# A change to a kernel

A Trainium2 kernel in Tile. Each change is traced through the code before it is run; then its result is given, and at the end why.

## The inputs

From the reference program:

~~~python
D_MODEL = 4096
BATCH = 1
SEQ = 256
DEPTH = 1
H_A = 16
QK_NOPE = 128
QK_ROPE = 64
QK_DIM_A = QK_NOPE + QK_ROPE
V_DIM_A = 128
Q_LORA = 1024
KV_LORA = 512
ROPE_THETA = 10000.0
H_B = 16
HEAD_DIM_B = 128
IDX_HEADS = 32
IDX_DIM = 64
TOPK_MAX = 256
N_BUCKETS = 32
MAX_DISTANCE = 128
Q_BLOCK = 128
EPS = 1e-6
WIDTH_A = H_A * V_DIM_A
WIDTH_B = H_B * HEAD_DIM_B
COL_SIZES = [
    Q_LORA,
    KV_LORA,
    QK_ROPE,
    H_B * HEAD_DIM_B,
    HEAD_DIM_B,
    HEAD_DIM_B,
    IDX_HEADS * IDX_DIM,
    IDX_DIM,
    IDX_HEADS,
    WIDTH_A,
    WIDTH_B,
    D_MODEL,
    D_MODEL,
]
IN_COLS = int(sum(COL_SIZES))
SPLIT_POINTS = [int(v) for v in np.cumsum(COL_SIZES)[:-1]]
kernel_name = "hybrid_mla_dsa_gated_merge"
_drawn_inputs = setup_inputs
def setup_inputs(seed: int = 0) -> dict:
    key = jax.random.key(seed)
    ks = jax.random.split(key, 20)
    f32 = jnp.float32
    nrm = lambda k, shape, fan: jax.random.normal(k, shape, f32) * (fan ** -0.5)
    gain = lambda k, n: 1.0 + 0.05 * jax.random.normal(k, (n,), f32)
    x = jax.random.normal(ks[0], (BATCH, SEQ, D_MODEL), f32)
    offset = jax.random.randint(ks[1], (BATCH, 1), 0, 1024, dtype=jnp.int32)
    positions = offset + jnp.arange(SEQ, dtype=jnp.int32)[None, :]
    return {
        "x": x,
        "positions": positions,
        "g_pre": gain(ks[2], D_MODEL),
        "w_in": nrm(ks[3], (D_MODEL, IN_COLS), D_MODEL),
        "g_q_lat": gain(ks[4], Q_LORA),
        "g_kv_lat": gain(ks[5], KV_LORA),
        "w_uq": nrm(ks[6], (Q_LORA, H_A * QK_DIM_A), Q_LORA),
        "w_ukv": nrm(ks[7], (KV_LORA, H_A * (QK_NOPE + V_DIM_A)), KV_LORA),
        "g_qn_a": gain(ks[8], QK_DIM_A),
        "g_kn_a": gain(ks[9], QK_DIM_A),
        "g_qn_b": gain(ks[10], HEAD_DIM_B),
        "g_kn_b": gain(ks[11], HEAD_DIM_B),
        "t5_bias": 0.5 * jax.random.normal(ks[12], (N_BUCKETS, H_B), f32),
        "p_a": nrm(ks[13], (WIDTH_A, D_MODEL), WIDTH_A),
        "p_b": nrm(ks[14], (WIDTH_B, D_MODEL), WIDTH_B),
        "w_o": nrm(ks[15], (D_MODEL, D_MODEL), D_MODEL),
    }
def setup_inputs(seed=0):
    import zlib
    import numpy as np
    out = dict(_drawn_inputs(seed))
    spreads = {}
    factors = {'g_pre': 3.266,
     'g_q_lat': 8.0,
     'g_kv_lat': 8.0,
     'g_qn_a': 8.0,
     'g_kn_a': 8.0,
     'g_qn_b': 8.0,
     'g_kn_b': 8.0,
     't5_bias': 3.109}
    for name, (base, spread) in spreads.items():
        noise = np.random.default_rng([zlib.crc32(name.encode()), seed]).standard_normal(out[name].shape)
        drawn = base * np.exp(spread * noise) if base else spread * noise
        out[name] = __import__('jax').numpy.asarray(drawn.astype(out[name].dtype))
    for name, factor in factors.items():
        out[name] = (out[name] * factor).astype(out[name].dtype)
    return out
~~~

## The kernel

This version passes the check below. Parts that the changes do not touch are left out, as marked.

~~~python
from collections import deque
from contextlib import ExitStack
import concourse.bass as bass
import concourse.tile as tile
from concourse import mybir
from concourse._compat import with_exitstack
from concourse.masks import make_identity
F32 = mybir.dt.float32
F32R = mybir.dt.float32r
BF16 = mybir.dt.bfloat16
I32 = mybir.dt.int32
AF = mybir.ActivationFunctionType
# ... lines 13 to 15 left out
P = 128
S = 256
D = 4096
KT = D // P
# ... lines 20 to 29 left out
C_GA, C_GB, C_MA, C_MB = 6048, 8096, 10144, 14240
@with_exitstack
def kernel_body(ctx: ExitStack, tc: tile.TileContext, x, positions, g_pre, w_in, g_q_lat,
                               g_kv_lat, w_uq, w_ukv, g_qn_a, g_kn_a, g_qn_b, g_kn_b, t5_bias, p_a, p_b,
                               w_o, cst, out):
    nc = tc.nc
    xf = x[0]
    of = out[0]
    cp = ctx.enter_context(tc.tile_pool(name="consts", bufs=1))
    ident = cp.tile([P, P], F32, name="ident")
    r = cp.tile([P, 2], F32, name="r")
    cp.tile([P, (-(nc.sbuf_base + 2 * 32 + P * 4) % 512) // 4], F32, name="fill")
    big = ctx.enter_context(tc.tile_pool(name="big", bufs=1))
    rp = ctx.enter_context(tc.tile_pool(name="fill2", bufs=1, side="right"))
    rp.tile([P, 120], F32, name="fill2")
    st_stack = ExitStack()
    st = st_stack.enter_context(tc.tile_pool(name="stream", bufs=1, side="right"))
    wk_stack = ExitStack()
    cq = wk_stack.enter_context(tc.tile_pool(name="consts2", bufs=1))
    ps_acc = ctx.enter_context(tc.tile_pool(name="ps_acc", bufs=2, space=PSUM))
    ps_tr = ctx.enter_context(tc.tile_pool(name="ps_tr", bufs=2, space=PSUM))
    ps_at = ctx.enter_context(tc.tile_pool(name="ps_at", bufs=2, space=PSUM))
# ... lines 52 to 58 stand in the diff
            self.eng, self.fixed, self.rate, self.credit = eng, fixed, rate, 0.0
        def __getattr__(self, name):
            fn = getattr(self.eng, name)
            def call(*args, **kw):
                out = args[0] if args else kw["out"]
                size = out
                if name in ("tensor_reduce",):
                    size = args[1] if len(args) > 1 else kw["in_"]
                n = 1
                for v in size.shape[1:]:
                    n *= v
                self.credit -= self.fixed + n * self.rate
                return fn(*args, **kw)
            return call
    dve = Meter(nc.vector, 0.07, 1.0 / 960)
    act = Meter(nc.scalar, 0.2, 1.0 / 1400)
    def copy_scaled(dst, src, scale=None):
        if scale is None:
            act.copy(dst, src)
        else:
            act.activation(dst, src, AF.Copy, scale=scale)
    def split(hi, lo, src, g=None):
        copy_scaled(hi, src, g)
        if g is None:
            dve.tensor_tensor(lo, src, hi.bitcast(F32), op=ALU.subtract)
        else:
            dve.scalar_tensor_tensor(lo, src, g, hi.bitcast(F32), op0=ALU.mult, op1=ALU.subtract)
# ... lines 86 to 89 left out
    def split_stacked(t, src):
        for e in range(2):
            own, other = slice(64 * e, 64 * e + 64), slice(64 - 64 * e, 128 - 64 * e)
            act.copy(t[e][own], src[own])
            dve.tensor_tensor(t[e][other], src[own], t[e][own].bitcast(F32), op=ALU.subtract)
    def flat(t):
        return t.rearrange("p a t -> p (a t)")
# ... lines 97 to 106 left out
    held = {"acc": 0, "nat": 0}
    LIMIT = {"nat": 3, "s": 2, "pth": 2, "qth": 2, "o": 2, "sq": 1, "mts": 2}
    def acquire(what):
        while held.get(what, 0) >= LIMIT[what]:
            yield
        held[what] = held.get(what, 0) + 1
# ... lines 113 to 115 left out
    def spawn(gen, ready=None, lane="prep", space=1):
        pending.append((gen, ready, lane, space))
    def step(g):
        try:
            next(g)
# ... lines 121 to 123 left out
    def tick(share=(1.4, 1.6)):
        clock["t"] += 1
        for p in list(pending) if not clock["stalled"] else ():
            gen, ready, lane, space = p
            if clock["t"] >= lanes.get(lane, 0) and (ready is None or ready()):
                pending.remove(p)
                active.append(gen)
# ... lines 131 to 134 left out
        for g in list(active):
# ... lines 136 to 138 left out
            if not step(g):
                active.remove(g)
    def idle():
        while len(active) > 1 or pending:
            yield
    def drain():
        while active or pending:
# ... lines 146 to 148 left out
    def stream(stat, w, segs, done, pre=None, each=None, now=True):
        spec = (stat, w, segs, done, pre, each)
# ... lines 151 to 154 left out
    LOOK_SPLIT, LOOK_LO, LOOK_DMA = 2, 2, 6
    def run_streams():
        units = plan
        raws, his, los = {}, {}, {}
        n = len(units)
        def dma(i):
            if i >= n or i in raws:
                return
            (_, w, segs, *_), u = units[i]
            raw = raws[i] = st.tile([P, 2, 512], F32, name="raw", bufs=4)
            for k0, k1 in ((0, 1), (1, 2)) if i == 0 else ((0, 2),):
                o = 0
                for c0, wd in segs:
                    nc.sync.dma_start(
                        raw[:, k0:k1, o:o + wd],
                        w[(u * 2 + k0) * P:(u * 2 + k1) * P, c0:c0 + wd].rearrange("(k p) c -> p k c", p=P))
# ... lines 171 to 173 left out
        def width(i):
            return sum(s[1] for s in units[i][0][2])
        def k_parts(i):
            return (slice(0, 1), slice(1, 2)) if i < 2 else (slice(0, 2),)
        def hi_part(i):
            if i >= n or i in his:
                return
            t = his[i] = st.tile([P, 2, 512], F32R, name="hi", bufs=LOOK_SPLIT + 1)
            for ks in k_parts(i):
                nc.scalar.copy(t[:, ks, :width(i)], raws[i][:, ks, :width(i)])
        def lo_part(i):
# ... lines 185 to 187 left out
            t = los[i] = st.tile([P, 2, 512], F32R, name="lo", bufs=LOOK_LO + 1)
            for ks in k_parts(i):
                nc.vector.tensor_tensor(t[:, ks, :wd], raws[i][:, ks, :wd], his[i][:, ks, :wd].bitcast(F32),
                                        op=ALU.subtract)
            raws[i] = None
# ... lines 193 to 199 left out
        h0 = his[0] = st.tile([P, 2, 512], F32R, name="hi", bufs=LOOK_SPLIT + 1)
        l0 = los[0] = st.tile([P, 2, 512], F32R, name="lo", bufs=LOOK_LO + 1)
        def load_g():
# ... lines 203 to 206 left out
            nc.vector.tensor_copy(h0[:, 0, :], raws[0][:, 0, :])
        x_half(0, load_g)
        nc.scalar.copy(h0[:, 1, :], raws[0][:, 1, :])
        for kk in range(2):
            nc.vector.tensor_tensor(l0[:, kk, :], raws[0][:, kk, :], h0[:, kk, :].bitcast(F32), op=ALU.subtract)
# ... lines 212 to 219 left out
        for i, (spec, u) in enumerate(units):
            stat, w, segs, done, pre, each = spec
            if u == 0:
                if pre is not None:
                    pre()
                while held["acc"] >= 2:
# ... lines 226 to 228 left out
                accs[id(spec)] = [acc[:, 0], acc[:, 1]], acc
            accm, acc = accs[id(spec)]
# ... lines 231 to 239 left out
            for kk in range(2):
                k = 2 * u + kk
                xh, xl = stat[1](k)
                if i == 0:
                    for m in range(2):
                        ms = slice(m * P, (m + 1) * P)
                        nc.tensor.matmul(accm[m][:, :wd], xh[:, ms], his[0][:, kk, :wd], start=k == 0, stop=False)
                        nc.tensor.matmul(accm[m][:, :wd], xl[:, ms], his[0][:, kk, :wd], start=False, stop=False)
# ... lines 248 to 251 left out
                    for m in range(2):
                        ms = slice(m * P, (m + 1) * P)
                        nc.tensor.matmul(accm[m][:, :wd], xh[:, ms], los[0][:, kk, :wd], start=False, stop=False)
                else:
                    for m in range(2):
                        ms = slice(m * P, (m + 1) * P)
                        mm3(accm[m][:, :wd], xh[:, ms], xl[:, ms], his[i][:, kk, :wd], los[i][:, kk, :wd],
                            k == 0, k == nk - 1)
                if kk == 0:
                    if each is not None:
# ... lines 262 to 264 left out
            if k == nk - 1:
                active.insert(0, done(acc))
    zeros = cq.tile([P, 512], BF16, name="zeros")
    nc.vector.memset(zeros, 0.0)
    busy_bank = ps_at.tile([P, 2, S], F32, name="at")
    def keep_busy(n):
        for _ in range(n):
            nc.tensor.matmul(flat(busy_bank), zeros[:, :P], zeros, start=True, stop=True)
# ... lines 273 to 280 left out
    def rsqrt_mean(dst, ssum, n, n_el):
        dve.tensor_scalar(dst, ssum, 1.0 / n, EPS, op0=ALU.mult, op1=ALU.add)
        nc.gpsimd.tensor_tensor(dst, dst, nhalf[:, :n_el], op=ALU.pow)
# ... lines 284 to 295 left out
    wk = wk_stack.enter_context(tc.tile_pool(name="work", bufs=1))
    b_stack = ExitStack()
    bp = b_stack.enter_context(tc.tile_pool(name="bpool", bufs=1))
# ... lines 299 to 306 left out
    def split_blocks(hi, lo, k0, tr, g0, between=None):
        if between is not None:
            between()
        for a in range(2):
            copy_scaled(hi[:, k0 + a, :], tr[:, a * S:(a + 1) * S], gcol(g0 + a))
        for a in range(2):
            dve.scalar_tensor_tensor(lo[:, k0 + a, :], tr[:, a * S:(a + 1) * S], gcol(g0 + a),
                                     hi[:, k0 + a, :].bitcast(F32), op0=ALU.mult, op1=ALU.subtract)
    xth, xtl = [], []
    for c in range(8):
        xth.append(big.tile([P, 4, S], F32R, name=f"h{c}"))
        xtl.append(big.tile([P, 4, S], F32R, name=f"l{c}"))
    stat_x = (KT, lambda k: (xth[k // 4][:, k % 4, :], xtl[k // 4][:, k % 4, :]))
    xnat = {}
    def x_dma(c, part=None):
# ... lines 322 to 325 left out
        b0, b1 = (0, 512) if part is None else (256 * part, 256 * part + 256)
# ... lines 327 to 357 left out
    def x_dma_consts():
        g2 = wk.tile([P, 2, S], F32, name="s", bufs=2)[:16, 0, :P]
        nc.gpsimd.dma_start(cst_sb, cst)
        nc.gpsimd.dma_start(g2[0:8, :], g_q_lat.rearrange("(k p) -> k p", p=P))
        nc.gpsimd.dma_start(g2[8:12, :], g_kv_lat.rearrange("(k p) -> k p", p=P))
        for i, g in ((12, g_qn_b), (13, g_kn_b), (14, g_qn_a), (15, g_kn_a)):
            nc.gpsimd.dma_start(g2[i:i + 1, :], g[None, 0:P])
# ... lines 365 to 369 left out
        for s4 in range(4):
# ... lines 371 to 374 left out
        def later():
# ... lines 376 to 445 left out
    def rope(dst, src, tab):
        tmp = wk.tile([P, 2, 2, 64], F32, name="ropetmp")
        if len(src.shape) == 3:
            tmp = tmp[:, :, 0, :]
            lo, hi = (slice(None), slice(None), slice(0, 32)), (slice(None), slice(None), slice(32, 64))
        else:
            lo = (slice(None), slice(None), slice(None), slice(0, 32))
            hi = (slice(None), slice(None), slice(None), slice(32, 64))
# ... lines 454 to 456 left out
        dve.tensor_tensor(dst, dst, tmp, op=ALU.add)
    def prep_rope():
        ang = bp.tile([P, 2, 32], F32, name="ang")
        t1 = bp.tile([P, 2, 32], F32, name="rt1")
        t2 = bp.tile([P, 2, 32], F32, name="rt2")
        sn = bp.tile([P, 2, 32], F32, name="sn")
        cs = bp.tile([P, 2, 32], F32, name="cs")
# ... lines 464 to 473 left out
        act.activation(t2, ang, AF.Sin, bias=zero1, scale=0.5)
        act.activation(cs, t1, AF.Sin, bias=zero1)
        yield
        dve.scalar_tensor_tensor(sn, t2, 2.0, cs, op0=ALU.mult, op1=ALU.mult)
        dve.scalar_tensor_tensor(t1, t2, -2.0, t2, op0=ALU.mult, op1=ALU.mult)
        dve.tensor_scalar(cs, t1, 1.0, None, op0=ALU.add)
        for m in range(2):
            for gi, tab, reps in ((0, rope_q, 2), (1, rope_k, 1)):
                g1, g2 = grot[:, gi, 0:32], grot[:, gi, 32:64]
# ... lines 483 to 492 left out
    def t5():
# ... lines 494 to 514 left out
        for g4 in range(16):
# ... lines 516 to 525 left out
            for m in range(2):
                dst = bias[:, m].rearrange("p h (b g) -> p b h g", b=4)
# ... lines 528 to 533 left out
    def evac(acc, width, scale):
        dst = yield from get_nat()
# ... lines 536 to 552 left out
        lg = ps_at.tile([P, 2, S], F32, name="at")
# ... lines 554 to 567 left out
    def done_qi(j):
        def done(acc):
# ... lines 570 to 585 left out
    def topk():
        yield
        for _ in range(TOPK // 8):
# ... lines 589 to 593 left out
        dve.tensor_scalar(score, score, -2.0e38, NEG, op0=ALU.is_gt, op1=ALU.mult)
        dve.tensor_tensor(score, score, cm, op=ALU.add)
        for h4 in range(4):
            for m in range(2):
                yield
                dst = bias[:, m, h4 * 4:(h4 + 1) * 4, :]
                dve.tensor_tensor(dst, dst, score[:, m, None, :].to_broadcast([P, 4, S]), op=ALU.add)
            state["masked"] = h4
    def softmax_pv(s, nmx, sign, vh, vl, o_dst):
# ... lines 603 to 608 left out
        for m in range(2):
            dve.tensor_scalar(s[:, m, :], s[:, m, :], sm[:, m:m + 1], None, op0=ALU.mult)
# ... lines 611 to 615 left out
        split(flat(ph), flat(pl), transpose4(lambda sc, m: s[:, m, sc * P:(sc + 1) * P]))
# ... lines 617 to 619 left out
        pv = ps_at.tile([P, 2, S], F32, name="at")
        for sc in range(2):
            mm3(pv[:, 0, :], vh[:, sc, :], vl[:, sc, :], ph[:, sc, :], pl[:, sc, :], sc == 0, sc == 1)
        release("pth")
        act.copy(o_dst, pv[:, 0, :])
# ... lines 625 to 630 left out
    def b_prep(qn, cell, j):
# ... lines 632 to 635 left out
        dve.tensor_reduce(rq, sq.rearrange("p m (h d) -> p m h d", d=P), axis=AX.X, op=ALU.add)
# ... lines 637 to 640 left out
        for hp in range(2):
            yield from acquire("qth")
            qh, ql = q_pair_tiles()
            split(flat(qh), flat(ql), transpose4(lambda a, m: qn[:, m, (hp * 2 + a) * P:(hp * 2 + a + 1) * P]),
                  gcol(G_QB))
            if hp == 0:
                dve.tensor_scalar(rq, rq, P ** -0.5, None, op0=ALU.mult)
# ... lines 648 to 652 left out
    def b_head(cell, j, hh):
# ... lines 654 to 659 left out
        lg = ps_at.tile([P, 2, S], F32, name="at")
        for m in range(2):
            ms = slice(m * P, (m + 1) * P)
# ... lines 663 to 666 left out
        for m in range(2):
            dve.scalar_tensor_tensor(s[:, m, :], lg[:, m, :], cell["rq"][:, m, hh:hh + 1], bias[:, m, h, :],
                                           op0=ALU.mult, op1=ALU.add)
# ... lines 670 to 676 left out
    def done_qb(j):
        def done(acc):
# ... lines 679 to 683 left out
            for hh in range(4):
                spawn(b_head(cell, j, hh), lane="head", space=3,
                      ready=lambda hh=hh: hh // 2 in cell and state.get("masked", -1) == 3)
            yield
        return done
    def chunk_qb(j):
        stream(stat_x, w_in, [(C_QB + 512 * j, 512)], done_qb(j))
    def gate(br, j, now=True):
        c0 = (C_GA if br == "a" else C_GB) + 512 * j
        def post(sg):
            gos = []
            for hp in range(2):
# ... lines 696 to 698 left out
                gos.append(go)
            yield
            yield
            for hp in range(2):
# ... lines 703 to 709 left out
                dve.tensor_tensor(go, tr, o, op=ALU.mult)
                h0 = 4 * j + 2 * hp
                nc.gpsimd.dma_start(go_d[0 if br == "a" else 1][:, h0:h0 + 2, :], go)
# ... lines 713 to 717 left out
        def done(acc):
# ... lines 719 to 722 left out
            for m in range(2):
                dve.scalar_tensor_tensor(sg[:, m, :], acc[:, m, :], r[:, m:m + 1], sg[:, m, :],
                                         op0=ALU.mult, op1=ALU.mult)
# ... lines 726 to 728 left out
        return stream(stat_x, w_in, [(c0, 512)], done, now=now)
# ... lines 730 to 732 left out
    def open_a():
        b_stack.close()
        A["stack"] = ExitStack()
        ap = A["ap"] = A["stack"].enter_context(tc.tile_pool(name="apool", bufs=1))
# ... lines 737 to 742 left out
    def latent(cn, i, dsth, dstl, k0, g0):
# ... lines 744 to 754 left out
        if i == 1:
            dve.tensor_tensor(A["r2"], A["ssl"][:, :, 0], A["ssl"][:, :, 1], op=ALU.add)
# ... lines 757 to 759 left out
    def done_latent(i):
        def done(acc):
# ... lines 762 to 768 left out
        return done
    stream(stat_x, w_in, [(C_CQ, 512)], done_latent(0))
    stream(stat_x, w_in, [(C_CQ + 512, 512)], done_latent(1))
    stream(stat_x, w_in, [(C_CKV, 512)], done_latent(2))
    stat_q = (8, lambda k: (A["cqh"][:, k, :], A["cql"][:, k, :]))
    stat_k = (4, lambda k: (A["ckh"][:, k, :], A["ckl"][:, k, :]))
    def a_q(qn, cell):
# ... lines 776 to 782 left out
        split(flat(qh), flat(ql), transpose4(lambda a, m: q4[:, m, a, 0:P]), gcol(G_QA))
# ... lines 784 to 788 left out
        dve.tensor_reduce(rq, sq[:, :, :384].rearrange("p m (h d) -> p m h d", d=192), axis=AX.X, op=ALU.add)
# ... lines 790 to 799 left out
        dve.tensor_scalar(rq, rq, -(192.0 ** -0.5), None, op0=ALU.mult)
        cell["rq"] = rq
        cell["q"] = (qh, ql, qre)
    def a_k(kn, cell, pr):
# ... lines 804 to 811 left out
        dve.tensor_reduce(rk, sq4, axis=AX.X, op=ALU.add)
        release("sq")
        dve.tensor_tensor(rk, rk, sskr[:, :, None].to_broadcast([P, 2, 2]), op=ALU.add)
# ... lines 815 to 818 left out
        split(vh, vl, kv4[:, :, :, P:])
# ... lines 820 to 830 left out
        while pr > 0 and ("a", 2 * pr - 1) not in started:
# ... lines 832 to 834 left out
        split(flat(kth), flat(ktl), transpose4(lambda a, m: knn[:, m, a, :]), gcol(G_KA))
# ... lines 836 to 838 left out
        split(flat(krh), flat(krl), transpose4(lambda a, m: krp[:, m, a].rearrange("p r d -> p (r d)")))
        cell["k"] = (kth, ktl, krh, krl)
        cell["v"] = (vh, vl)
    def a_head(cell, pr, a):
# ... lines 843 to 850 left out
        lg = ps_at.tile([P, 2, S], F32, name="at")
        for m in range(2):
            ms = slice(m * P, (m + 1) * P)
# ... lines 854 to 858 left out
        started.add(("a", 2 * pr + a))
        s = f32_tile()
        nmx = wk.tile([P, 2], F32, name="nmx", bufs=4)
        for m in range(2):
            dve.tensor_tensor_reduce(out=s[:, m, :], in0=lg[:, m, :], in1=cm[:, m, :],
                                     scale=cell["rq"][:, m, a:a + 1], scalar=3.0e38, op0=ALU.add, op1=ALU.min,
# ... lines 865 to 875 left out
            spawn(a_k(kn, cell, pr), ready=lambda: pr == 0 or ("a", 2 * pr - 1) in o_done)
            for a in range(2):
                spawn(a_head(cell, pr, a), lane="head", space=3,
                      ready=lambda: "q" in cell and "k" in cell)
            yield
        return (stream(stat_q, w_uq, [(384 * pr, 384)], done_q, now=False),
                stream(stat_k, w_ukv, [(512 * pr, 512)], done_k, now=False))
    started = set()
    q0, k0 = pair(0)
    plan += q0 + k0
    for pr, (br, j) in enumerate((("b", 0), ("b", 1), ("a", 0), ("b", 2), ("a", 1), ("b", 3), ("a", 2)), 1):
        g = gate(br, j, now=False)
        qu, ku = pair(pr)
        c1, c2 = GCUT
        plan += g[:c1] + qu + g[c1:c2] + ku + g[c2:]
    gate("a", 3)
# ... lines 892 to 897 stand in the diff
        A["stack"].close()
        wk_stack.close()
        F["px"] = ctx.enter_context(tc.tile_pool(name="sumpool", bufs=1))
        F["pa"] = ctx.enter_context(tc.tile_pool(name="wide", bufs=1))
    def split_w(hi, lo, src):
        nc.scalar.copy(hi, src)
# ... lines 904 to 913 stand in the diff
    def a_sums(sums, a):
        v = nc.vector.tensor_tensor
        a11, a21, a12, a22 = (a[:, :, q, :] for q in range(4))
        s1, s2, s4 = (sums[:, :, q, :] for q in range(3))
        v(s1, a21, a22, op=ALU.add)
        v(a21, a21, a11, op=ALU.subtract)
        v(s2, s1, a11, op=ALU.subtract)
        v(s4, a12, s2, op=ALU.subtract)
    def pair_of(q, p):
        return flat(F[q][p // 2][:, 2 * (p % 2):2 * (p % 2) + 2, :])
    def pack(ps, t, tiles=None):
        n = len(ps)
        a = t[:, 0:512 * n].rearrange("p (c q t) -> p c q t", c=n, q=4)
        sums = t[:, 512 * n:896 * n].rearrange("p (c q t) -> p c q t", c=n, q=3)
        hl = {q: [pair_of(q, p) for p in ps] for q in "hl"}
        for i in range(n):
# ... lines 930 to 936 stand in the diff
        for i in range(n):
            nc.vector.tensor_tensor(hl["l"][i][:, P:2 * P], a[:, i, 1, :], hl["h"][i][:, P:2 * P].bitcast(F32),
                                    op=ALU.subtract)
        nc.vector.tensor_tensor(xl, sums, xh.bitcast(F32), op=ALU.subtract)
    def wraw():
        return F["pa"].tile([P, 4, 512], F32, name="wraw", bufs=3)
    def out_sig(d, sg, b):
        nc.gpsimd.dma_start(sig_d[d][:, 512 * b:512 * b + 512].rearrange("(m p) c -> p m c", p=P), sg)
    def done_ma(b):
        def done(acc):
            if b == 0:
                yield from idle()
                open_wide()
            sg = wraw()[:, 0:2, :]
            for m in range(2):
                nc.scalar.activation(sg[:, m, :], acc[:, m, :], AF.Sigmoid, scale=r[:, m:m + 1])
# ... lines 953 to 955 left out
        return done
    def each_pack(u):
        cc = {4: 0, 10: 1, 1: 2, 7: 3}.get(u)
        if cc is not None:
            pack((4 * cc, 4 * cc + 2), flat(wraw()))
    for b in range(2):
        units_b = stream(stat_x, w_in, [(C_MA + 512 * b, 512)], done_ma(b), each=each_pack if b else None, now=False)
        plan += units_b[::2] + units_b[1::2]
    sched = []
    def block(w, c0, order, end, npairs=16, base=0, sets="cs"):
        seq = [(u[0], int(u[1:])) if isinstance(u, str) else u for u in order]
        b = {"w": w, "c0": c0, "end": end, "base": base, "sets": sets, "on": set(), "c": None, "s": None, "ev": None}
        prods = [i for i, u in enumerate(seq) if u[0] in "sp"]
        last_s = max([i for i in prods if seq[i][0] == "s"], default=None)
        for i, (kind, p) in enumerate(seq):
            sched.append({"kind": kind, "p": p, "b": b if kind in "sp" else None, "last_s": i == last_s,
                          "last": i == prods[-1], "at": prods.index(i) if i in prods else None})
    def bank_set(which):
        if which == "c":
            tr = [bank() for _ in range(2)]
            at = [flat(ps_at.tile([P, 2, S], F32, name="at")) for _ in range(2)]
            return [tr[0], tr[1], at[0], at[1]]
        t = [ps_acc.tile([P, 2, 512], F32, name="acc") for _ in range(2)]
        return [t[0][:, 0], t[0][:, 1], t[1][:, 0], t[1][:, 1]]
    def banks_c(b):
        if b["c"] is None:
            b["c"] = dict(zip(QUARTERS, bank_set(b["sets"][0])))
        return b["c"]
    def banks_s(b):
        if b["s"] is None:
            b["s"] = dict(zip(("p1", "p7", "p5", "p6"), bank_set(b["sets"][1])))
        return b["s"]
# ... lines 988 to 1004 stand in the diff
            row = (2 * p + kk) * P
            nc.sync.dma_start(flat(t[:, 2 * q:2 * q + 2, :]), b["w"][row:row + P, b["c0"]:b["c0"] + 1024])
    def new_a(c):
# ... lines 1008 to 1047 stand in the diff
                nc.vector.tensor_tensor(lo, src, hi.bitcast(F32), op=ALU.subtract)
            return
        raw = raws[i]
        if kind == "s":
            t = tops[i] = wsum()
            v = nc.vector.tensor_tensor
            v(t[:, 0:2, :], raw[:, 3, None, :].to_broadcast([P, 2, 512]), raw[:, 1:3, :], op=ALU.subtract)
            v(t[:, 2, :], raw[:, 1, :], t[:, 1, :], op=ALU.subtract)
            v(raw[:, 3, :], raw[:, 0, :], t[:, 2, :], op=ALU.subtract)
        h = his[i] = F["pa"].tile([P, 4, 512], F32R, name="whi", bufs=3)
        l = los[i] = F["pa"].tile([P, 4, 512], F32R, name="wlo", bufs=3)
# ... lines 1059 to 1066 stand in the diff
        new = id(o) not in b["on"]
        b["on"].add(id(o))
        mm3(o, ah, al, bh, bl, new, stop)
    def unit_s(i, u):
        b = u["b"]
        p = b["base"] + u["p"]
        h, l = pair_of("h", p), pair_of("l", p)
        xh, xl = SUMS[p]
        bh, bl, th, tl = his[i], los[i], hits[i], lots[i]
        sb = banks_s(b)
        def q(t, j):
            return t[:, j * P:(j + 1) * P]
        end = u["last_s"]
        product(b, sb["p5"], q(xh, 0), q(xl, 0), th[:, 1, :], tl[:, 1, :], end)
        product(b, sb["p6"], q(xh, 1), q(xl, 1), th[:, 2, :], tl[:, 2, :], end)
        product(b, sb["p7"], q(h, 1), q(l, 1), th[:, 0, :], tl[:, 0, :], end)
        product(b, sb["p1"], q(h, 0), q(l, 0), bh[:, 2, :], bl[:, 2, :], end)
        cb = banks_c(b)
        product(b, cb[0, 0], q(h, 2), q(l, 2), bh[:, 0, :], bl[:, 0, :], False)
        product(b, cb[0, 1], q(xh, 2), q(xl, 2), bh[:, 1, :], bl[:, 1, :], False)
        product(b, cb[1, 0], q(h, 3), q(l, 3), bh[:, 3, :], bl[:, 3, :], False)
    def unit_p(i, u, after=None):
        b = u["b"]
        cb = banks_c(b)
        for m, h in QUARTERS:
            for kk in range(2):
                k = 2 * (b["base"] + u["p"]) + kk
                ah, al = F["h"][k // 4][:, k % 4, m * P:(m + 1) * P], F["l"][k // 4][:, k % 4, m * P:(m + 1) * P]
# ... lines 1095 to 1104 stand in the diff
        v(e[0, 1], s["p6"], e[0, 0], op=ALU.add)
        v(e[1, 0], s["p7"], e[0, 1], op=ALU.add)
        v(e[0, 1], s["p5"], e[0, 1], op=ALU.add)
        v(e[1, 1], s["p5"], e[1, 0], op=ALU.add)
    def sum_late(b, m, h, cs=slice(0, 512)):
        e = b["ev"][m, h]
# ... lines 1111 to 1117 stand in the diff
    def end_sig(d, c0):
        def end(b):
            def finish(m):
                for h in range(2):
                    e = b["ev"][m, h]
                    nc.scalar.activation(e, e, AF.Sigmoid, scale=r[:, m:m + 1])
                    nc.gpsimd.dma_start(sig_d[d][m * P:(m + 1) * P, c0 + 512 * h:c0 + 512 * h + 512], e)
            later.append((2, lambda: join(b, 1)))
            later.append((3, lambda: finish(0)))
            later.append((5, lambda: finish(1)))
        return end
    mixed = "p3 p5 s0 s1 p7 s2 s4 p9 s6 p11 s8 s10 p13 s12 s14 p15".split()
    gates = [(1, 0)] + [(d, cb) for cb in range(1, 4) for d in range(2)]
    for n, (d, cb) in enumerate(gates):
        order = mixed
        if n == 0:
            order = "p1 p3 s0 k1 p5 s2 p7 s4 p9 s6 p11 s8 s10 p13 s12 s14 p15".split()
        if n == len(gates) - 1:
# ... lines 1136 to 1180 stand in the diff
        nc.gpsimd.dma_start(b["ev"][m, h], at_out(xf, b["c0"], m, h), accum_op=ALU.add)
    def end_out(b):
        def finish():
            for q in QUARTERS:
                add_x(b, *q)
            for q in QUARTERS:
                nc.gpsimd.dma_start(at_out(of, b["c0"], *q), b["ev"][q])
        later.append((2, lambda: join(b, 1)))
        later.append((3, finish))
# ... lines 1190 to 1196 stand in the diff
            order = "p3 p5 s0 s1 p7 s2 s4 p9 s6 s8 p11 s10 s12 s14 p13 p15".split()
        block(w_o, 1024 * cb, order, end_out if cb < 3 else None, sets=("sc", "cs")[cb % 2])
    def on_unit(u):
# ... lines 1200 to 1240 stand in the diff
                    sums_early(b)
                    if b["end"] is None:
                        for q in QUARTERS:
                            add_x(b, *q)
            elif u["kind"] == "p" and u["last"] and b["end"] is None:
                def after(m, h):
                    for q in range(2) if (m, h) == (1, 1) else (None,):
                        cs = slice(0, 512) if q is None else slice(256 * q, 256 * q + 256)
# ... lines 1249 to 1255 stand in the diff
            if b is not None and u["last"] and b["end"] is not None:
                b["end"](b)
            for d in (raws, tops, los, hits, lots):
                d.pop(i, None)
    def pre(*fs):
        def go():
            for f, i in fs:
                f(i)
        return go
    at_end[-5] = pre((raw_dma, 0))
    at_end[-3] = pre((raw_dma, 1))
    at_end[-2] = pre((prep, 0))
    at_end[-1] = pre((raw_dma, 2), (prep, 1))
    ctx.enter_context(tc.manual_schedule())
    run_streams()
    drain()
    st_stack.close()
    run_wide()
def _constants():
# ... lines 1275 to 1277 left out
    for b in range(N_BUCKETS):
        if b == 0:
            thr[b] = -1.0e9
        elif b < half:
# ... lines 1282 to 1289 left out
_INS = ["x", "positions", "g_pre", "w_in", "g_q_lat", "g_kv_lat", "w_uq", "w_ukv", "g_qn_a", "g_kn_a",
        "g_qn_b", "g_kn_b", "t5_bias", "p_a", "p_b", "w_o"]
def kernel(**inputs):
# ... lines 1293 to 1300 left out
    for name, a in feeds:
        arrays[f"in_{name}"] = a
        args.append(nc.dram_tensor(f"in_{name}", a.shape, _mybir.dt.from_np(a.dtype), kind="ExternalInput").ap())
    o = nc.dram_tensor("out_0", (1, S, D), F32, kind="ExternalOutput").ap()
# ... lines 1305 to 1308 left out
~~~

## The check

Each version is built for the chip and then run in the instruction-level simulator with its race detector on. The run must end, and the outputs must be finite and agree with the reference within bounds. A version can fail by a data race, a semaphore race, a deadlock, NaN or inf, wrong values, a read of memory that it has not written, or a refusal by the build. The simulator fills memory that was never written with NaN and refuses most reads of bytes that still belong to an earlier tile. Tile gives a tile its slot at its first write; tiles of one tag take their slots in the order in which the code first writes them, while other ready work may be reordered; a deadlock over slots is found when the kernel is built.

## Change 1, to the kernel above

~~~diff
--- before.py
+++ after.py
@@ -52,7 +52,8 @@
     dp = ctx.enter_context(tc.tile_pool(name="scratch", bufs=1, space=bass.MemoryType.DRAM))
     ob_d = dp.tile([P, NH, S], F32, name="ob_d")
     go_d = [dp.tile([P, NH, S], F32, name=f"go_d{i}") for i in range(2)]
-    mt_d = dp.tile([P, KT, S], F32, name="mt_d")
+    mt_d = [dp.tile([P, KT, S], F32R, name=f"mt_d{i}") for i in range(2)]
+    ms_d = [dp.tile([P, 9, 3, P], F32R, name=f"ms_d{i}") for i in range(2)]
     sig_d = [dp.tile([S, D], F32, name=f"sig_d{i}") for i in range(2)]
     class Meter:
         def __init__(self, eng, fixed, rate):
@@ -892,6 +893,7 @@
     F = {"h": xth, "l": xtl}
     SUMS = {}
     EXTRA = 1
+    PACKED_HEADS = (6, 10, 12, 14)
     QUARTERS = [(m, h) for m in range(2) for h in range(2)]
     wide_stack = ExitStack()
     def open_wide():
@@ -904,10 +906,9 @@
         nc.vector.tensor_tensor(lo, src, hi.bitcast(F32), op=ALU.subtract)
     def wsum():
         return F["pa"].tile([P, 3, 512], F32, name="wsum")
-    def sum_tiles(ps):
-        name = 8 if EXTRA in ps else ps[0] // 4
-        pool = F["px" if name < 8 else "py"]
-        hl = [pool.tile([P, len(ps), 3, P], F32R, name=f"{q}{name}") for q in ("xh", "xl")]
+    def sum_tiles(g):
+        ps = (4 * g, 4 * g + 2) if g < 4 else (EXTRA,)
+        hl = [F["px" if g < 4 else "py"].tile([P, len(ps), 3, P], F32R, name=f"{q}{g}") for q in ("xh", "xl")]
         for i, p in enumerate(ps):
             SUMS[p] = flat(hl[0][:, i]), flat(hl[1][:, i])
         return hl
@@ -930,7 +931,7 @@
             nc.vector.tensor_tensor(t[:, 512 * i:512 * i + 512], hl["h"][i].bitcast(F32), hl["l"][i].bitcast(F32),
                                     op=ALU.add)
         a_sums(sums, a)
-        xh, xl = sum_tiles(ps) if tiles is None else tiles
+        xh, xl = tiles or sum_tiles(4 if EXTRA in ps else ps[0] // 4)
         for i in range(n):
             nc.scalar.copy(hl["h"][i][:, P:2 * P], a[:, i, 1, :])
         nc.scalar.copy(xh, sums)
@@ -988,17 +989,14 @@
     raws, tops, his, los, hits, lots = {}, {}, {}, {}, {}, {}
     asked = set()
     def raw_dma(i):
-        if i >= len(sched) or i in asked:
+        if i >= len(sched) or i in asked or sched[i]["kind"] not in "spg":
             return
         asked.add(i)
         u = sched[i]
         kind, p, b = u["kind"], u["p"], u["b"]
-        if kind not in "spgm":
-            return
         t = raws[i] = wraw()
-        if kind in "gm":
-            src = go_d[p // 2][:, 8 * (p % 2):8 * (p % 2) + 8, :] if kind == "g" else mt_d[:, 8 * p:8 * p + 8, :]
-            nc.sync.dma_start(flat(t), src.rearrange("p k t -> p (k t)"))
+        if kind == "g":
+            nc.sync.dma_start(flat(t), flat(go_d[p // 2][:, 8 * (p % 2):8 * (p % 2) + 8, :]))
             return
         for kk in range(2):
             q = 1 - kk if kind == "s" else kk
@@ -1008,40 +1006,51 @@
         F["h"][c] = big.tile([P, 4, S], F32R, name=f"h{c}")
         F["l"][c] = big.tile([P, 4, S], F32R, name=f"l{c}")
         return F["h"][c], F["l"][c]
-    def sum_parts():
-        return [F["pb"].tile([P, 3, 512], F32R, name=q, bufs=F["nsum"]) for q in ("whs", "wls")]
+    def tail_set():
+        return F["pb"].tile([P, 6, 512], F32R, name="set1")
+    def sum_parts(b):
+        F["nset"] = 1 - F.get("nset", 1)
+        if F["nset"] and b["w"] is not p_a and b["w"] is not p_b:
+            t = tail_set()
+            return t[:, 0:3], t[:, 3:6]
+        F["nset"] = 0
+        return [F["pb"].tile([P, 3, 512], F32R, name=f"set0{q}") for q in "hl"]
+    def branch_set():
+        if "set" not in F:
+            F["set"] = tail_set()
+        return F["set"]
+    def misc():
+        return branch_set()[:, 0:4].bitcast(F32)
+    def evc():
+        return F["pb"].tile([P, 512], F32, name="evc", bufs=2)
+    def quarter_tiles():
+        return [evc(), evc()] + [branch_set()[:, i].bitcast(F32) for i in (4, 5)]
     def prep(i):
         if i >= len(sched) or i in his:
             return
         u = sched[i]
         kind, p = u["kind"], u["p"]
         his[i] = None
-        if kind == "t":
+        if kind in "tl":
             return
         if kind == "k":
             pack((p,), flat(wsum()), F.pop("late", None))
             return
-        if kind in "gm":
-            raw = flat(raws[i])
+        if kind in "gd":
+            raw = flat(raws[i]) if kind == "g" else flat(misc())
             hl = [new_a(2 * p + q) for q in range(2)]
             parts = [(flat(hl[q][0]), flat(hl[q][1]), raw[:, 1024 * q:1024 * q + 1024]) for q in range(2)]
-            if kind == "m" or p % 2:
-                n = 1 if (kind, p) == ("m", 3) else 2
-                ps = (4 * p, 4 * p + 2)
-                w = flat(wsum())
-                rc = raw.rearrange("p (c q t) -> p c q t", c=2, q=8)
-                xh, xl = sum_tiles(ps)
-                if n == 1:
+            ps = [q for q in range(2) if 4 * p + 2 * q in (PACKED_HEADS if kind == "g" else (12,))]
+            if ps:
+                n, c = len(ps), slice(ps[0], ps[-1] + 1)
+                xh, xl = sum_tiles(p)
+                if kind == "d":
                     F["late"] = xh[:, 1:2], xl[:, 1:2]
-                todo = [(w[:, 0:384 * n], rc[:, 0:n, 0:4], xh[:, 0:n], xl[:, 0:n])]
-                if kind == "m" and EXTRA // 4 == p:
-                    i = EXTRA % 4 // 2
-                    eh, el = sum_tiles((EXTRA,))
-                    todo.append((w[:, 768:1152], rc[:, i:i + 1, 4:8], eh, el))
-                for t, a, eh, el in todo:
-                    sums = t.rearrange("p (c q t) -> p c q t", q=3, t=P)
-                    a_sums(sums, a)
-                    parts.insert(0, (eh, el, sums))
+                w = flat(wsum())[:, 0:384 * n]
+                a_sums(w.rearrange("p (c q t) -> p c q t", q=3, t=P),
+                       raw.rearrange("p (c q t) -> p c q t", c=2, q=8)[:, c, 0:4])
+                parts.insert(0, (xh[:, c].rearrange("p c q t -> p (c q t)"),
+                                 xl[:, c].rearrange("p c q t -> p (c q t)"), w))
             for hi, _, src in parts:
                 nc.scalar.copy(hi, src)
             for hi, lo, src in parts:
@@ -1059,8 +1068,7 @@
         n = 3 if kind == "s" else 4
         split_w(h[:, :n, :], l[:, :n, :], raw[:, :n, :])
         if kind == "s":
-            ht, lt = sum_parts()
-            hits[i], lots[i] = ht, lt
+            ht, lt = hits[i], lots[i] = sum_parts(u["b"])
             split_w(ht, lt, t)
             split_w(h[:, 3, :], l[:, 3, :], raw[:, 3, :])
     def product(b, o, ah, al, bh, bl, stop):
@@ -1095,10 +1103,10 @@
                 product(b, cb[m, h], ah, al, his[i][:, 2 * kk + h, :], los[i][:, 2 * kk + h, :], u["last"] and kk == 1)
             if after is not None:
                 after(m, h)
-    def ev_tiles(name="ev"):
-        return {q: F["pb"].tile([P, 512], F32, name=f"{name}{i}") for i, q in enumerate(QUARTERS)}
+    def ev_tiles():
+        return [F["pb"].tile([P, 512], F32, name=f"ev{i}") for i in range(4)]
     def sums_early(b):
-        e = b["ev"] = ev_tiles("ew" if b["w"] is p_b else "ev")
+        e = b["ev"] = dict(zip(QUARTERS, quarter_tiles() if b["w"] is p_b else ev_tiles()))
         s = b["s"]
         v = nc.vector.tensor_tensor
         nc.scalar.copy(e[0, 0], s["p1"])
@@ -1111,7 +1119,11 @@
         nc.vector.tensor_tensor(e[:, cs], b["c"][m, h][:, cs], e[:, cs], op=ALU.add)
     def join(b, m):
         for h in range(2):
-            t = F["pb"].tile([P, 512], F32, name="evc", bufs=2)
+            if b["w"] is p_a:
+                t = F["px"].tile([P, 2, 3, P], F32R, name="xh2" if h == 0 else "xl2")
+                t = t.rearrange("p c q t -> p (c q t)")[:, 0:512].bitcast(F32)
+            else:
+                t = evc()
             nc.scalar.copy(t, b["c"][m, h])
             nc.gpsimd.dma_start(b["ev"][m, h], t, accum_op=ALU.add)
     later = []
@@ -1136,45 +1148,85 @@
             order = mixed[:15] + ["g0", "p15"]
         block(w_in, (C_MA, C_MB)[d] + 1024 * cb, order, end_sig(d, 1024 * cb), sets=("cs", "sc")[n % 2])
     def load_sig(d, cb):
-        t = F["sig"] = F["pb"].tile([P, 4, 512], F32, name="misc")
-        for m in range(2):
-            nc.gpsimd.dma_start(flat(t[:, 2 * m:2 * m + 2, :]), sig_d[d][m * P:(m + 1) * P, 1024 * cb:1024 * cb + 1024])
-    def end_branch(b):
+        for m in range(2):
+            nc.gpsimd.dma_start(flat(misc()[:, 2 * m:2 * m + 2, :]),
+                                sig_d[d][m * P:(m + 1) * P, 1024 * cb:1024 * cb + 1024])
+    def times_sig(e, m):
+        for h in range(2):
+            nc.vector.tensor_tensor(e[m, h], e[m, h], misc()[:, 2 * m + h, :], op=ALU.mult)
+    def end_pa(b):
+        def finish(m):
+            times_sig(b["ev"], m)
+            if m == 1:
+                load_sig(1, b["c0"] // 1024)
+        F["merged"] = b["ev"]
+        later.append((2, lambda: join(b, 1)))
+        later.append((3, lambda: finish(0)))
+        later.append((5, lambda: finish(1)))
+    def end_pb(b):
         def finish():
-            for m, h in QUARTERS:
-                nc.vector.tensor_tensor(e[m, h], e[m, h], F["sig"][:, 2 * m + h, :], op=ALU.mult)
-                if b["w"] is p_b:
+            for m in range(2):
+                times_sig(b["ev"], m)
+                for h in range(2):
                     a = F["merged"][m, h]
-                    nc.vector.tensor_tensor(a, a, e[m, h], op=ALU.add)
-            if b["w"] is p_a:
-                F["merged"] = e
-        e = b["ev"]
+                    nc.vector.tensor_tensor(a, a, b["ev"][m, h], op=ALU.add)
         for q in QUARTERS:
             sum_late(b, *q)
         later.append((1, finish))
     def transpose_merged(cb):
         banks = bank_set("c")
         e = F["merged"]
-        t = F["pb"].tile([P, 4, 512], F32, name="misc")
+        dst = quarter_tiles() if cb < 3 else [misc()[:, j, :] for j in range(4)]
         for j2 in range(4):
             for a in range(2):
                 for m in range(2):
                     j = 2 * j2 + a
                     nc.tensor.transpose(banks[j2][:, a * S + m * P:a * S + (m + 1) * P],
                                         e[m, j // 4][:, (j % 4) * P:(j % 4 + 1) * P], ident)
-            nc.scalar.copy(t[:, j2, :], banks[j2])
-        nc.gpsimd.dma_start(mt_d[:, 8 * cb:8 * cb + 8, :].rearrange("p k t -> p (k t)"), flat(t))
+            nc.scalar.copy(dst[j2], banks[j2])
+        if cb < 3:
+            later.append((1, lambda: keep_merged(cb, dst)))
+    def keep_merged(cb, raw):
+        hi, lo = branch_set()[:, 0:4], [t.bitcast(F32R) for t in raw]
+        sums = [(i, 2 * i, sum_tiles(0), cb) for i in range(2)]
+        sums[1] = (1, 2) + sums[0][2:]
+        if EXTRA // 4 == cb:
+            sums.append((0, EXTRA % 4, sum_tiles(4), 4))
+        for i, j, (xh, xl), _ in sums:
+            a_sums(xl[:, i:i + 1].bitcast(F32), raw[j].rearrange("p (c q t) -> p c q t", c=1, q=4))
+        packed = [j for _, j, *_ in sums]
+        js = sorted(range(4), key=lambda j: j in packed)
+        for j in js:
+            nc.scalar.copy(hi[:, j], raw[j])
+        for _, _, (xh, xl), g in sums[:1] + sums[2:]:
+            nc.scalar.copy(xh, xl.bitcast(F32))
+        for j in js:
+            nc.vector.tensor_tensor(lo[j], raw[j], hi[:, j].bitcast(F32), op=ALU.subtract)
+        for _, _, (xh, xl), g in sums[:1] + sums[2:]:
+            nc.vector.tensor_tensor(xl, xl.bitcast(F32), xh.bitcast(F32), op=ALU.subtract)
+        nc.gpsimd.dma_start(flat(mt_d[0][:, 8 * cb:8 * cb + 8, :]), flat(hi))
+        for j in range(4):
+            nc.gpsimd.dma_start(flat(mt_d[1][:, 8 * cb + 2 * j:8 * cb + 2 * j + 2, :]), lo[j])
+        for _, _, hl, g in sums[:1] + sums[2:]:
+            for q in range(2):
+                n = hl[q].shape[1]
+                nc.gpsimd.dma_start(ms_d[q][:, 2 * g:2 * g + n], hl[q])
+    def load_merged(c):
+        for q, t in enumerate(new_a(c)):
+            nc.gpsimd.dma_start(flat(t), flat(mt_d[q][:, 4 * c:4 * c + 4, :]))
+        for g in {0: (0, 4), 2: (1,), 4: (2,)}.get(c, ()):
+            for q, t in enumerate(sum_tiles(g)):
+                nc.gpsimd.dma_start(t, ms_d[q][:, 2 * g:2 * g + t.shape[1]])
     for cb in range(4):
-        oa = f"p0 p1 p2 t{cb - 1} p3 s4 p5 s6 p7".split()
-        ob = "p0 p1 p2 s4 p3 s6 p5 p7".split()
+        oa = f"p0 p1 p2 t{cb - 1} p3 p4 p5 s6 p7".split()
+        ob = "p0 p1 s2 p3 s4 p5 s6 p7".split()
         if cb == 0:
-            oa = "p0 p1 g1 p2 p3 p5 g2 s4 s6 p7".split()
-            ob = "p0 p1 g3 p2 p3 s4 p5 s6 p7".split()
+            oa = "p0 p1 g1 p2 p3 g2 p4 p5 g3 s6 p7".split()
         elif cb == 3:
-            oa = "p0 p1 p2 t2 p3 s4 p5 m0 s6 p7".split()
-            ob = "p0 p1 p2 s4 p3 m1 p5 s6 p7".split()
-        block(p_a, 1024 * cb, oa, end_branch, sets="sc")
-        block(p_b, 1024 * cb, ob, end_branch, base=8, sets="cs")
+            oa = "p0 p1 p2 t2 p3 l0 p4 l1 p5 s6 p7".split()
+            ob = "p0 l2 p1 l3 s2 p3 l4 s4 l5 p5 s6 p7".split()
+        block(p_a, 1024 * cb, oa, end_pa, sets="sc")
+        block(p_b, 1024 * cb, ob, end_pb, base=8, sets="cs")
     def at_out(ap, c0, m, h):
         return ap[m * P:(m + 1) * P, c0 + 512 * h:c0 + 512 * h + 512]
     def add_x(b, m, h):
@@ -1190,7 +1242,7 @@
     for cb in range(4):
         order = mixed
         if cb == 0:
-            order = "p3 p5 t3 p7 m2 p9 s0 s1 p11 s2 s4 m3 p13 s6 s8 p14 s10 s12 p15".split()
+            order = "p3 p5 t3 p7 p9 d3 s0 s1 p11 s2 s4 p13 s6 s8 p14 s10 s12 p15".split()
         elif cb == 1:
             order = mixed[:4] + ["k14"] + mixed[4:]
         elif cb == 3:
@@ -1200,41 +1252,32 @@
         b = u["b"]
         if b["w"] is p_a and u["at"] == 6:
             load_sig(0, b["c0"] // 1024)
-        if b["w"] is p_b and u["at"] == 2:
-            load_sig(1, b["c0"] // 1024)
-    def open_pb(n):
-        if n:
-            F["pbs"].close()
-        else:
-            F["py"] = ctx.enter_context(tc.tile_pool(name="sumpool2", bufs=1, side="right"))
-        F["pbs"] = ctx.enter_context(ExitStack())
-        F["pb"] = F["pbs"].enter_context(tc.tile_pool(name=f"wide2{n}", bufs=1, side="right"))
-        F["nsum"] = 1 if n == 1 else 2
-        if n == 1:
-            sum_parts(), ev_tiles("ev"), ev_tiles("ew")
     def run_wide():
-        open_pb(0)
-        first = {id(w): next(i for i, u in enumerate(sched) if u["b"] is not None and u["b"]["w"] is w)
-                 for w in (p_a, w_o)}
+        F["py"] = ctx.enter_context(tc.tile_pool(name="sumpool2", bufs=1, side="right"))
+        F["pb"] = ctx.enter_context(tc.tile_pool(name="wide2", bufs=1, side="right"))
+        units = [i for i, u in enumerate(sched) if u["b"] is not None]
+        loads = [i for i, u in enumerate(sched) if u["kind"] in "spg"]
+        done = 1
         for i, u in enumerate(sched):
             b = u["b"]
-            if i == first[id(p_a)] + 5:
-                open_pb(1)
-            if i == first[id(w_o)] + 4:
-                open_pb(2)
             if b is not None:
                 on_unit(u)
-            prep(i + 2)
-            for j in range(3, 6):
-                raw_dma(i + j)
-            for n, f in list(later):
-                later.remove((n, f))
-                if n > 1:
-                    later.append((n - 1, f))
-                else:
-                    f()
+                upto = next((j for j in units if j > i and sum(i < k <= j for k in units) == 2), len(sched) - 1)
+                while done < upto:
+                    done += 1
+                    prep(done)
+                for j in [j for j in loads if j > done][:3]:
+                    raw_dma(j)
+                for n, f in list(later):
+                    later.remove((n, f))
+                    if n > 1:
+                        later.append((n - 1, f))
+                    else:
+                        f()
             if u["kind"] == "t":
                 transpose_merged(u["p"])
+            elif u["kind"] == "l":
+                load_merged(u["p"])
             elif u["kind"] == "s":
                 unit_s(i, u)
                 if u["last_s"]:
@@ -1249,7 +1292,7 @@
                         sum_late(b, m, h, cs)
                         nc.sync.dma_start(at_out(of, b["c0"], m, h)[:, cs], b["ev"][m, h][:, cs])
                 unit_p(i, u, after)
-            elif u["kind"] == "p" and u["last"] and b["w"] in (w_in, w_o):
+            elif u["kind"] == "p" and u["last"] and b["w"] is not p_b:
                 unit_p(i, u, lambda m, h, b=b: join(b, 0) if (m, h) == (0, 1) else None)
             elif u["kind"] == "p":
                 unit_p(i, u)
~~~

### Trace

1. Hunks in order.
 - `mt_d` becomes two F32R DRAM tiles, and `ms_d` (two tiles, `[P,9,3,P]`) is new.
 - `PACKED_HEADS = (6, 10, 12, 14)` is new.
 - `sum_tiles(g)` names its tiles `xh{g}`/`xl{g}`, in `px` for g<4 and in `py` for g=4. `pack` follows.
 - `raw_dma` handles only kinds s, p and g.
 - `sum_parts(b)` alternates between `set0h/set0l` and `set1`. `branch_set`, `misc`, `evc` and `quarter_tiles` are new. `prep` gets kinds d and l.
 - `ev_tiles` now serves ev0..3 only, and p_b's evacuation uses `quarter_tiles`.
 - `join` for p_a takes its temporaries from `px` under the names `xh2`/`xl2`.
 - `end_branch` splits into `end_pa`/`end_pb`. `transpose_merged`, `keep_merged` and `load_merged` store merged data already split. The orders oa, ob and w_o cb0 change.
 - `run_wide` opens one `wide2` pool, and preps up to the second following unit.
 - The last-p join now covers p_a too.

2. Lookahead. Take w_o cb0, "p3 p5 t3 p7 p9 d3 s0 s1 ...". At p3, `upto` is p7 and the prep of t3 is a no-op. At p5, `upto` is p9. t3 then runs and writes `misc()`. At p7 the second following unit is s0, so d3 and s0 are prepped. Could d3 read `misc()` before the transposes write it? No: t3 stands before p7 in the list.

3. Tag `set1`, one slot. In w_in, `sum_parts` takes `set1` on every second call. In the branches the test on `b["w"]` forces set0, and `F["nset"]` is left at 0. `F["set"]` is first written by `load_sig(0, 0)` at p_a cb0's unit with at==6. Its last read is the prep of d3. The prep of s0 in w_o toggles nset from 0 to 1 and takes a new `tail_set()`. d3 is prepped before s0, so the old tile has no reader after the new tile's first write. Closed by the `done += 1; prep(done)` order.

4. `misc` contents over one cb. p_a cb loads sig 0 at at==6 (s6). `end_pa` schedules finish(0) at 3 units and finish(1) at 5 units into p_b, and the latter calls `load_sig(1, ...)`. `end_pb` multiplies one unit later, at p_a's next p0. t{cb} follows p2 and `keep_merged` runs at p3, writing branch_set 0:4. The next `load_sig(0, ...)` comes at s6. Each write follows the previous content's last read in the code, and Tile orders them. Closed.

5. `evc` and ev tags. The last w_in block's join(b,1) runs at the second unit of p_a cb0 and finish(1) at the fifth, p4. `sums_early` of p_a comes at s6, so ev0..3 are free in code order. p_b's `quarter_tiles` takes two evc slots at its s6. Its last reads are in `end_pb`'s finish, before t takes two more. Closed.

6. The first `xh2`. In p_a cb0, oa = "p0 p1 g1 p2 p3 g2 p4 p5 g3 s6 p7". The prep of g2 forms `ps = [q for q in range(2) if 4 * p + 2 * q in PACKED_HEADS]`. With p=2 the candidates are 8 and 10, so ps = [1]. It calls `sum_tiles(2)`, which creates `F["px"].tile([P, 2, 3, P], ..., name="xh2")` and `xl2` and sets SUMS[8] and SUMS[10]. The slice c = 1:2 receives hi and lo. Pool `sumpool` has bufs=1, so each name has one slot.

7. Who reads SUMS[10]? p_b has base=8, and cb0's ob keeps the default "p0 p1 s2 p3 s4 p5 s6 p7". `unit_s` computes `p = b["base"] + u["p"]` = 10 for s2, then `xh, xl = SUMS[p]`. The same holds for cb 1, 2 and 3, and `load_merged(4)`, which replaces group 2, comes only at l4, after s2 of cb3. The g2 tiles must therefore live from p_a cb0 until p_b cb3's s2.

8. The second `xh2`. On p_a's last unit p7 the condition is now `b["w"] is not p_b`, so `join(b, 0)` runs after quarter (0,1). In it: `t = F["px"].tile([P, 2, 3, P], F32R, name="xh2" if h == 0 else "xl2")`, then `nc.scalar.copy(t, b["c"][m, h])`. This is a new tile with the g2 tile's name, in the same one-slot pool. Its first write needs the g2 tile's slot, which is released only after all of that tile's accessors, including the TensorE reads in p_b's s2.

9. Does something let s2 go first? The block p_a has sets="sc", so `banks_c` takes the two `ps_acc` tiles. p_b has sets="cs", so its `banks_s`, first used at s2, takes new `acc` tiles from the same two slots. Those wait for p_a's c banks to be read, and one of the readers is the very `nc.scalar.copy(t, ...)` in `join(b, 0)`. The cycle in cb0 is:
 - the ScalarE copy waits for the release of the first `xh2`;
 - that release waits for s2's matmuls on `q(xh, 0)`;
 - s2's matmuls wait for acc slots, held until the copy has read them.
 
 Even without the banks, `tc.manual_schedule()` is entered and the copy stands before s2 in the code, ahead of other ScalarE work that later units need, such as the hi copies.

10. Could the join hold the same tile object, as a view of the old one? No: it calls `.tile(...)` anew and does not go through SUMS. Could it use dead bytes of the group instead? It takes elements 0:512 of 768, and pair 10's sums occupy 384:768, so even a shared slot would overlap 128 of them. Could SUMS[10] be rebuilt before s2? `sum_tiles(2)` is called only by the preps of g2 and w_in's pack and by l4, none of which lies between p_a's p7 and p_b's s2. The suspicion stands.

11. Other groups: p_a's s6 uses SUMS[6] (group 1), and p_b's s4 and s6 use 12 and 14 (group 3). `keep_merged` uses `sum_tiles(0)` and `sum_tiles(4)`, whose pairs 0, 2 and 1 have no s unit in the branches. Only group 2 clashes, with pair 10 as its live pair.

12. `keep_merged` store and load. ms_d has 9 columns: groups 0..3 take 2g:2g+2, and group 4 takes column 8 alone. `load_merged(0)` reads groups 0 and 4, `load_merged(2)` group 1, `load_merged(4)` group 2, each written by cb 0, 1 and 2. Group 3 comes from d3 and the late k14. `new_a(c)` for l0, l1 at p_a cb3 follows p3, so pairs 0..3 have had their last use. Closed.

13. Weighing. The order, set1, misc and store places close. The `xh2` clash is certain on every schedule: the join's temporary asks for the one slot of a tile still to be read by p_b's s2, while s2's banks wait on that join. The forecast is a deadlock over slots, found when the kernel is built. A less likely form is a refused read of the replaced tile's bytes.

Verdict before the run: it deadlocks (chance of passing: 5 in 100).

### Result

The version deadlocked.

~~~text
DeadlockException: Deadlock detected!
Tile xh2_15522 (needed by I-15523, InstTensorCopy from kernel.py::1127) is waiting for a slot of tag 'xh2' (without tag= or offset=, a tile's tag is its name) of pool 'sumpool' (bufs=1); all of that tag's slots are held by xh2_15282.
Tile wraw_15554 (needed by I-15555, InstDMACopy from kernel.py::1004) is waiting for a slot of tag 'wraw' (without tag= or offset=, a tile's tag is its name) of pool 'wide' (bufs=3); all of that tag's slots are held by wraw_15432, wraw_15466, wraw_15507.
If the tiles on a line above must be live at the same time, raise bufs= for their tag or give some of them another tag.
  line 1348, in kernel: with _tile.TileContext(nc) as tc:
~~~

## Trying a fix

Steps 6 to 9 found it: `xh2_15522`, wanted by I-15523, the copy of `join`, needs the one slot that group 2's `xh2_15282` holds; `wraw_15554` queues behind. The temporaries need storage without live sums: `evc`, whose two slots are idle there.

~~~diff
--- before.py
+++ after.py
@@ -1120,9 +1120,5 @@
     def join(b, m):
         for h in range(2):
-            if b["w"] is p_a:
-                t = F["px"].tile([P, 2, 3, P], F32R, name="xh2" if h == 0 else "xl2")
-                t = t.rearrange("p c q t -> p (c q t)")[:, 0:512].bitcast(F32)
-            else:
-                t = evc()
+            t = evc()
             nc.scalar.copy(t, b["c"][m, h])
             nc.gpsimd.dma_start(b["ev"][m, h], t, accum_op=ALU.add)
~~~

Group 2 now keeps its slot until `load_merged(4)`. The `evc` order becomes: `keep_merged` stores, the two joins of p_a, p_b's quarters, then the next transposes. Each holder has its last reader earlier in the code, and both joins precede s2's banks. No bytes are added. What remains is a second fault hidden behind the build error, such as in the one-slot `set0` tiles or the stored sums, which seems unlikely. Chance of passing: 86 in 100.

The patched version passed the check.

The run confirms that with `evc` in `join` for every block the build orders all instructions and the outputs agree; the patched version was not run on a chip. It cures the fault. It gives up the separate `sumpool` buffers for p_a's join: its copies now also wait for `keep_merged`'s stores out of `evc`, and p_b's quarters for the joins' additions. The change otherwise stands.

## Why change 1 failed

A one-slot tag gives its slot to a new tile only after every accessor of the old tile, lookups such as `SUMS[p]` included. The check's own text adds that tiles of one tag are first written in the order in which the code writes them; the rest is that under `tc.manual_schedule()` the copy in `join` stands on ScalarE ahead of the hi copies that s2, the old tile's reader, needs.

Before the change only `sum_tiles` made tiles under these names. `join` took `evc` for every block, and the branches did not use it: `end_branch` added the c banks with `sum_late`.

On a chip. The build stops while the instructions are being ordered, so no program exists and nothing reaches a chip.

The trace in hindsight. At the least, steps 6 to 8 hold, and they decided the case. Step 10's overlap of 512 − 384 = 128 elements recounts too. The acc leg of step 9 fits `sets="sc"` against `sets="cs"`, but the message names only `xh2` and `wraw`; the code order given at the end of that step is enough. The result settles step 13's doubt between a slot deadlock and a refused read. Step 5 follows the two `evc` slots through p_b and the transposes, and the patched version rests on the same order. The trace named no second fault, and none showed; the deciding steps used printed lines.

To carry over. When a temporary borrows another tile's name in a one-slot pool, list every later access of the current holder, including reads through a lookup such as `SUMS[p]`, and confirm that all come before the temporary's first write in the code. After choosing another name, check in the same way who holds its slots before and after, as with `evc` between `keep_merged` and p_b's quarters here.
